# A change to a kernel

A Trainium2 kernel in raw Bass. Each change is traced through the code before it is run; then its result is given, and at the end why.

## The inputs

From the reference program:

~~~python
D_MODEL = 1024
BATCH = 1
SEQ = 256
DEPTH = 1
GRID_W = 64
CTX_LEN = 256
MIX_WIDTH = D_MODEL
POOL_WIDTH = MIX_WIDTH // 2
N_POOL_GROUPS = 4
POOL_GROUP_DIM = POOL_WIDTH // N_POOL_GROUPS
POOL_WINDOWS = (2, 4, 8, 16)
ATTN_WIDTH = MIX_WIDTH - POOL_WIDTH
N_HEADS = 8
HEAD_DIM = ATTN_WIDTH // N_HEADS
NA_KH = 8
NA_KW = 16
NA_QB = 16
NA_KB = 32
NA_NCB = GRID_W // NA_QB
D_FF = 4 * D_MODEL
N_MOD = 6
EPS = 1e-6
CHUNK = 64
A_HEADS = D_MODEL // 128
A_HEAD_DIM = 64
A_LEFT_CHUNKS = 8
A_BAND = A_LEFT_CHUNKS + 1
A_MAX_REL = 128
B_HEADS = D_MODEL // 128
B_Q_LORA = D_MODEL // 4
B_KV_LORA = D_MODEL // 8
B_NOPE = 64
B_ROPE = 32
B_V_DIM = 64
B_QK_DIM = B_NOPE + B_ROPE
ROPE_THETA = 10000.0
Q_BLOCK = 128
A_WIDTH = A_HEADS * A_HEAD_DIM
B_WIDTH = B_HEADS * B_V_DIM
D_MIX = A_WIDTH + B_WIDTH
IN_COLS = 3 * A_WIDTH + B_Q_LORA + B_KV_LORA + B_ROPE
D_FF_2 = ((8 * D_MODEL // 3 + 127) // 128) * 128
NEG_INF = -1e30
_drawn_inputs = setup_inputs
def setup_inputs(seed=0):
    out = dict(first_inputs(seed))
    for name, value in second_inputs(seed + 1).items():
        if name != "x":
            out[name + "_2"] = value
    return out
def setup_inputs(seed=0):
    import zlib
    import numpy as np
    out = dict(_drawn_inputs(seed))
    spreads = {}
    factors = {'rpb': 8.0,
     'ffn1_norm_2': 2.842,
     'mix_norm_2': 4.282,
     'a_q_norm_2': 8.0,
     'a_k_norm_2': 8.0,
     'b_q_lat_norm_2': 8.0,
     'b_kv_lat_norm_2': 6.834,
     'b_q_nope_norm_2': 8.0,
     'b_q_rope_norm_2': 8.0,
     'b_k_nope_norm_2': 8.0,
     'b_k_rope_norm_2': 8.0,
     'ffn2_norm_2': 2.886}
    for name, (base, spread) in spreads.items():
        noise = np.random.default_rng([zlib.crc32(name.encode()), seed]).standard_normal(out[name].shape)
        drawn = base * np.exp(spread * noise) if base else spread * noise
        out[name] = __import__('jax').numpy.asarray(drawn.astype(out[name].dtype))
    for name, factor in factors.items():
        out[name] = (out[name] * factor).astype(out[name].dtype)
    return out
~~~

## The kernel

This version passes the check below. Parts that the changes do not touch are left out, as marked.

~~~python
from contextlib import ExitStack
import numpy as np
import concourse.bass as bass
from concourse import mybir
F32 = mybir.dt.float32
F32R = mybir.dt.float32r
ALU = mybir.AluOpType
ACT = mybir.ActivationFunctionType
AX_X = mybir.AxisListType.X
P = 128
D = 1024
KT = D // P
L = 256
FM = 32
F2 = 22
EPS = 1e-6
# ... lines 17 to 42 left out
def stream_plan():
# ... lines 44 to 63 left out
    def ffn(a):
        for what, f in mlp_order(F2, FFN_LAG):
            if what == "up" and f < 2:
                s.extend((a + "_rows", 2 * f + j, 1024, "H") for j in range(2))
            elif what == "up":
                s.append((a + "_gate", f - 2, 1024, "H"))
                s.append((a + "_up", f - 2, 1024, "H"))
            else:
                s.append((a + "_down", f, 1024, "H"))
# ... lines 73 to 82 stand in the diff
def build(nc, t):
    with ExitStack() as ctx:
        def sb(name, shape, dt=F32):
            return ctx.enter_context(nc.sbuf_tensor(name, shape, dt))
        def sem(name):
            return ctx.enter_context(nc.semaphore(name))
# ... lines 89 to 93 left out
        T = sb("T", [P, 2, KT, 512], F32R)
        Th, Tl = T[:, 0], T[:, 1]
# ... lines 96 to 99 left out
        sc = [sb(f"sc{i}", [P, 512]) for i in range(3)]
        PT = [sb(f"PT{i}", [P, 4, L]) for i in range(2)]
        big_at = nc.sbuf_base
        big = sb("big", [P, 11776])
        st = sb("st", [P, 1152])
        ones = sb("ones", [P, P])
        ps = [ctx.enter_context(nc.psum_tensor(f"ps{i}", [P, 512], F32)) for i in range(8)]
        def col(name, a=0, b=None):
            at, n = COLS[name]
            return cols[:, at + a:at + (n if b is None else b)]
        stat_at = [0]
        def stat(n):
            a = stat_at[0]
            stat_at[0] += n
            assert stat_at[0] <= 1152
            return st[:, a:a + n]
        ident = col("ident")
# ... lines 117 to 123 left out
        NK = 416
# ... lines 125 to 127 left out
        dT = PT[0]
        inv = big[:, 10400:11424].rearrange("p (g w) -> p g w", g=4)
        acc = big[:, 1024:2048]
        flat = [PT[i][:, :, :].rearrange("p a b -> p (a b)") for i in range(2)]
        srcs = [x[:, 0, :], x[:, 1, :], cx[:, 0, :], cx[:, 1, :]]
        dsts = [xn[:, 0, :], xn[:, 1, :], cx[:, 0, :], cx[:, 1, :]]
# ... lines 134 to 140 stand in the diff
            return buf[:, 2 * i:2 * i + 2, :].rearrange("p a b -> p (a b)")
        qTa = big[:, 0:1024].rearrange("p (a b) -> p a b", a=4)
        kTa = big[:, 1024:2048].rearrange("p (a b) -> p a b", a=4)
        Va = big[:, 2048:3072].rearrange("p (a b) -> p a b", a=2)
        qTb = big[:, 3072:5120].rearrange("p (a b) -> p a b", a=8)
        kTb = big[:, 5120:7168].rearrange("p (a b) -> p a b", a=8)
# ... lines 147 to 153 stand in the diff
        sq = [G1[:, 0:512], G1[:, 512:1024]]
        qln = [junk[0][:, 0:384], junk[1][:, 0:384]]
        mask = col("mask").rearrange("p (t w) -> p t w", t=2)
        half, idle = stat(8), stat(1)
# ... lines 158 to 164 stand in the diff
        krn, gq8 = stat(64), stat(1)
        lat_s, lat_v, lat_r = stat(6), stat(6), stat(6)
        qk_s, qk_v, qk_r = ([stat(8) for _ in range(4)] for _ in range(3))
        qh_s, qh_v, qh_r = ([stat(8) for _ in range(4)] for _ in range(3))
        kh_s, kh_v, kh_r = ([stat(4) for _ in range(4)] for _ in range(3))
        plan = stream_plan()
        H = [n for n, c in enumerate(plan) if c[3] == "H"]
# ... lines 172 to 174 left out
        CH = {plan[n][0:2]: h for h, n in enumerate(H)}
# ... lines 176 to 179 left out
        blocks = [(3072 + 2048 * i, 4096 + 2048 * i) for i in range(4)] + [(8192, 9216), (0, 1024), (2048, 10240),
# ... lines 181 to 190 left out
        def lead(h):
            n = h
            while n + 1 < NH and PREV[n + 1] < h:
                n += 1
            return n
# ... lines 196 to 198 left out
        s_cols, s_late, s_x, s_cx, s_inv, s_b1, s_bA, s_g1, s_g2, s_gp, s_out = (
            sem("s_" + n) for n in ("cols", "late", "x", "cx", "inv", "b1", "bA", "g1", "g2", "gp", "out"))
        s_hi, s_lo, s_used, s_msum, s_whole = (sem("s_" + n) for n in ("hi", "lo", "used", "msum", "whole"))
        s_half, s_const, s_silz, s_silu, s_sc1b, s_rowA, s_rowD, s_rowT, s_mod, s_ss1, s_v, s_rs, s_xn = (
            sem("s_" + n) for n in ("half", "const", "silz", "silu", "sc1b", "rowA", "rowD", "rowT", "mod", "ss1", "v",
                                    "rs", "xn"))
        s_xTp, s_xTa, s_Th1, s_T1 = (sem("s_" + n) for n in ("xTp", "xTa", "Th1", "T1"))
        s_uz, s_u, s_q, s_k, s_vv, s_pwz, s_win, s_poolp, s_pTh, s_pTl = (
            sem("s_" + n) for n in ("uz", "u", "q", "k", "vv", "pwz", "win", "poolp", "pTh", "pTl"))
# ... lines 208 to 215 stand in the diff
        s_mra, s_mrd, s_hrP, s_hra, s_hrd, s_ra, s_sum, s_si, s_fd, s_ha, s_hl = (
            sem("s_" + n) for n in ("mra", "mrd", "hrP", "hra", "hrd", "ra", "sum", "si", "fd", "ha", "hl"))
        s_rot, s_gq8, s_latsq, s_latv, s_latr, s_lat, s_lT, s_lTh, s_lTl = (
            sem("s_" + n) for n in ("rot", "gq8", "latsq", "latv", "latr", "lat", "lT", "lTh", "lTl"))
        s_kr, s_qr, s_qksq, s_qks, s_qkv, s_qkr, s_qkn, s_qkT, s_qkTa, s_va = (
            sem("s_" + n) for n in ("kr", "qr", "qksq", "qks", "qkv", "qkr", "qkn", "qkT", "qkTa", "va"))
        s_qhsq, s_qhs, s_qhv, s_qhr, s_qhn, s_khsq, s_khs, s_khv, s_khr, s_khn, s_vb, s_thP, s_thA = (
            sem("s_" + n) for n in ("qhsq", "qhs", "qhv", "qhr", "qhn", "khsq", "khs", "khv", "khr", "khn", "vb", "thP",
                                    "thA"))
# ... lines 225 to 233 stand in the diff
        QB, KB, VB, LB = [4, 5], [6, 7], [4, 5], [6, 7]
        AHEAD_B = [[4, 5], [4, 5], LB, [4, 5]]
# ... lines 236 to 247 stand in the diff
            return 12 + 2 * (b - 2) + i + 1
        def rs_at(b, i, which):
# ... lines 250 to 264 left out
        def xt(k, off, i):
            return (Th[:, k, off + i * P:off + (i + 1) * P], Tl[:, k, off + i * P:off + (i + 1) * P])
# ... lines 267 to 273 left out
        def bias2(h, i, n):
            j = 8 * i + h
            return arena[:, j * L:j * L + n] if h < 8 else mask[:, i, 0:n]
        def pairs(u):
            return u.rearrange("p (j c) -> p j c", c=2)
        def twice(u):
            return u.unsqueeze(2).broadcast_to([P, u.shape[1], 2])
        def wide(u, heads, c0):
            v = u[:, :, c0:c0 + 16]
            return v.broadcast_to([P, 8, 16]) if heads == 1 else v
        block = ctx.enter_context(nc.Block())
        @block.sync
# ... lines 286 to 292 stand in the diff
                if n == CH_AT["w_in_q", 0]:
                    e.dma_start(cx, t["ctx"].rearrange("(i p) d -> p i d", p=P)).then_inc(s_cx, 16)
                    e.dma_start(big[:, 10400:11424], t["invcnt"].partition_broadcast(P)).then_inc(s_inv, 16)
# ... lines 296 to 330 left out
        def _(e):
# ... lines 332 to 346 left out
            def rotate(i, src, cos, sin, heads, dst, s, n0):
                a, b = (u[:, 0:heads, :] for u in rab)
                e.tensor_tensor(a, src, cos[:, i, :].unsqueeze(1).broadcast_to([P, heads, 32]), ALU.mult).then_inc(s, 1)
                e.tensor_tensor(b, src, sin[:, i, :].unsqueeze(1).broadcast_to([P, heads, 32]), ALU.mult).then_inc(s, 1)
                e.wait_ge(s, n0 + 2)
                e.tensor_tensor(dst[:, :, 64:80], wide(a, heads, 0), wide(b, heads, 16), ALU.subtract).then_inc(s, 1)
                e.tensor_tensor(dst[:, :, 80:96], wide(b, heads, 0), wide(a, heads, 16), ALU.add).then_inc(s, 1)
                e.wait_ge(s, n0 + 4)
# ... lines 355 to 357 left out
            e.tensor_tensor(lat_r, lat_v, half[:, 0:6], ALU.pow).then_inc(s_latr, 1)
            e.wait_ge(s_rot, 4)
# ... lines 360 to 374 stand in the diff
            scales(3)
            for i in range(2):
# ... lines 377 to 380 left out
        def _(e):
            split_at = [0]
            def split(upto):
                while split_at[0] <= min(upto, NH - 1):
                    h = split_at[0]
                    n, w = H[h], plan[H[h]][2]
                    e.wait_ge(s_raw[n % RAW], lands(n))
                    if PREV[h] >= 0:
                        e.wait_ge(s_used, PREV[h] + 1)
# ... lines 390 to 396 stand in the diff
                        e.wait_ge(s_pv, 16)
                    e.activation(HI[SLOT[h]][:, 0:w], raw[n % RAW][:, 0:w], ACT.Copy).then_inc(s_hi, 1)
                    split_at[0] += 1
# ... lines 400 to 408 left out
            def load_table(fn):
                e.wait_ge(s_half, 1)
                if tables[0]:
                    e.wait_ge(s_table, tables[0])
                tables[0] += 1
                e.activation(idle, half[:, 0:1], fn).then_inc(s_table, 1)
# ... lines 415 to 487 left out
            def near_attention():
                for n in range(11):
# ... lines 490 to 495 left out
                    if n < 8:
                        for hh in range(2):
# ... lines 498 to 500 left out
                            e.activation(u, u, ACT.Exp, bias=nsm[:, j:j + 1], scale=-1.0,
                                         accum_out=nsr[:, j:j + 1]).then_inc(s_nexp, 1)
                    m = n - 1
                    if 0 <= m < 8:
# ... lines 505 to 509 left out
                        e.activation(PT1[2 * m % 4], ps[2][:, :], ACT.Copy).then_inc(s_npa, 1)
# ... lines 511 to 513 left out
                        split(CH["w_out", n - 3])
# ... lines 515 to 541 stand in the diff
                    e.wait_ge(s_xadd, x_n(b, i, n))
# ... lines 543 to 555 left out
            def turned(b, i, k0, k1):
                gain, banks, here = GAIN[b], TURN_B[b][i], slice(i * P, (i + 1) * P)
                for k in range(k0, k1):
                    src = ps[banks[k % 4]][:, 0:P]
# ... lines 560 to 663 left out
            for i in range(2):
                for n, (c0, c1) in enumerate(((0, 256), (256, 384), (384, 416))):
                    if 3 * i + n >= 2:
                        e.wait_ge(s_latsq, 3 * i + n - 1)
                    e.activation(sq[(3 * i + n) % 2][:, 0:c1 - c0], ps[LB[i]][:, c0:c1], ACT.Square,
                                 accum_out=lat_s[:, 3 * i + n:3 * i + n + 1]).then_inc(s_latsq, 1)
            for j in range(4):
                split(lead(CH["w_in2_q", j]))
            for c, g in ((0, col("g_ql", 0, 1)), (1, col("g_ql", 1, 2)), (2, col("g_kvl"))):
                e.wait_ge(s_lT, c + 1)
                e.activation(Th[:, c, L:], ps[c][:, 0:L], ACT.Copy, scale=g).then_inc(s_lTh, 1)
            def qk_squares(p, banks, h):
# ... lines 676 to 682 stand in the diff
            def qk_turned(p, banks, dst, g):
                for i in range(2):
                    e.wait_ge(s_qkT, 2 * p + i + 1)
                    e.activation(dst[:, :, i * P:(i + 1) * P], ps[banks[i]][:, :].rearrange("p (a q) -> p a q", a=4),
# ... lines 687 to 748 stand in the diff
            swiglu(2, "ffn2")
            split(NH - 1)
            for i in range(2):
                if i == 0:
                    e.wait_ge(s_part, 5)
                else:
                    e.wait_ge(s_used, NH)
# ... lines 756 to 761 left out
        def _(e):
# ... lines 763 to 777 left out
            def split(upto):
                while split_at[0] <= min(upto, NH - 1):
                    h = split_at[0]
                    n, w = H[h], plan[H[h]][2]
                    while sum_at[0] < len(M) and M[sum_at[0]] < n:
                        sum_mod()
                    e.wait_ge(s_hi, h + 1)
                    e.tensor_tensor(LO[SLOT[h]][:, 0:w], raw[n % RAW][:, 0:w], HI[SLOT[h]][:, 0:w],
                                    ALU.subtract).then_inc(s_lo, 1)
                    split_at[0] += 1
# ... lines 788 to 930 left out
            e.scalar_tensor_tensor(out=A2, in0=sc2, scalar=1.0, in1=col("g_mlp"), op0=ALU.add,
                                   op1=ALU.mult).then_inc(s_A2, 1)
# ... lines 933 to 975 stand in the diff
                e.wait_ge(squares, count)
                e.tensor_scalar(bv[:, q:q + 1], bs[:, 2 * q:2 * q + 1], bs[:, 2 * q + 1:2 * q + 2], EPS, ALU.add,
                                ALU.add).then_inc(s_v, 1)
# ... lines 979 to 1129 left out
            def qk_scales(p):
                for i in range(2):
                    m = 2 * p + i
                    e.wait_ge(s_qksq, m + 1)
                    e.tensor_reduce(qk_s[m], sq[i][:, :].rearrange("p (h d) -> p h d", h=8), AX_X,
                                    ALU.add).then_inc(s_qks, 1)
                    e.wait_ge(s_qks, m + 1)
                    e.tensor_scalar(qk_v[m], qk_s[m], 1 / 64, EPS, ALU.mult, ALU.add).then_inc(s_qkv, 1)
            def qk_scaled(p, banks):
                for i in range(2):
                    m = 2 * p + i
                    e.wait_ge(s_qkr, m + 1)
                    if p:
                        e.wait_ge(s_qkT, i + 1)
                    e.tensor_tensor(qn[i].rearrange("p (h d) -> p h d", h=8),
                                    ps[banks[i]][:, :].rearrange("p (h d) -> p h d", h=8),
                                    qk_r[m].unsqueeze(2).broadcast_to([P, 8, 64]), ALU.mult).then_inc(s_qkn, 1)
            def q_sums(i, n):
                m = 2 * i + n
                o = sq[m % 2][:, 0:384].rearrange("p (h d) -> p h d", h=4)
                s, v = qh_s[m], qh_v[m]
                e.wait_ge(s_qhsq, m + 1)
                e.tensor_reduce(s[:, 0:4], o[:, :, 0:64], AX_X, ALU.add).then_inc(s_qhs, 1)
                e.tensor_reduce(s[:, 4:8], o[:, :, 64:96], AX_X, ALU.add).then_inc(s_qhs, 1)
                e.wait_ge(s_qhs, 2 * m + 2)
                e.tensor_scalar(v[:, 0:4], s[:, 0:4], 1 / 64, EPS, ALU.mult, ALU.add).then_inc(s_qhv, 1)
                e.tensor_scalar(v[:, 4:8], s[:, 4:8], 1 / 32, EPS, ALU.mult, ALU.add).then_inc(s_qhv, 1)
            def q_scaled(i, n):
                m = 2 * i + n
                r, src = qh_r[m], ps[FB[i][n]][:, 0:384].rearrange("p (h d) -> p h d", h=4)
# ... lines 1160 to 1209 stand in the diff
            h = boundary(3)
            swiglu(2, "ffn2")
# ... lines 1212 to 1229 left out
        def _(e):
# ... lines 1231 to 1373 left out
            def near_attention():
                e.wait_ge(s_mcol, 1)
                for n in range(10):
# ... lines 1377 to 1407 left out
                    if 0 <= m < 8:
# ... lines 1409 to 1416 left out
                        for c, v in ((0, 2), (1, 3), (2, i), (3, 1 - i)):
                            r = slice(e0, e0 + 32) if c == 3 else slice(0, P)
                            for hh in range(2):
                                hd = 2 * hp + hh
                                mm = e.matmul(ps[6][64 * hh:64 * hh + 64, m % 4 * P:m % 4 * P + P],
# ... lines 1422 to 1434 left out
                for k in (2, 3):
                    out_first("w_out", k)
# ... lines 1437 to 1481 stand in the diff
                tstat(CH[name, k], ACCB, lhs, 512, k == 0, k == 7).then_inc(s_used, 1)
            def out_first(name, k):
                return tstat(CH[name, k], [ACCB[0]], [[xt(k, L, 0)]], 512, k == 0, k == 7)
            def out_second(name, k):
                tstat(CH[name, k], [ACCB[1]], [[xt(k, L, 1)]], 512, k == 0, k == 7).then_inc(s_used, 1)
# ... lines 1487 to 1602 left out
            def by_row(name, banks, js):
                for j in js:
                    lhs = [[xt(2 * j + i, 0, 0), xt(2 * j + i, 0, 1)] for i in range(2)]
                    tstat(CH[name, j], [[b] for b in banks], lhs, 512, j == 0, j == 3).then_inc(s_used, 1)
            def qk_turned(p, banks):
                for i in range(2):
                    e.wait_ge(s_qkn, 2 * p + i + 1)
                    for a in range(4):
                        m = e.transpose(ps[banks[i]][:, a * P:(a + 1) * P], qn[i][:, a * P:(a + 1) * P], ident)
                    m.then_inc(s_qkT, 1)
            by_row("w_in2_q", QB, range(4))
            e.wait_ge(s_lat, 6)
            for c in range(3):
# ... lines 1616 to 1671 stand in the diff
            second(0)
# ... lines 1673 to 1777 left out
~~~

## The check

Each version is built for the chip and then run in the instruction-level simulator with its race detector on. The run must end, and the outputs must be finite and agree with the reference within bounds. A version can fail by a data race, a semaphore race, a deadlock, NaN or inf, wrong values, a read of memory that it has not written, or a refusal by the build. The simulator fills memory that was never written with NaN and refuses most reads of bytes that still belong to an earlier tile. The race detector takes semaphore waits and drains, with what follows from them, as order. Queue order serves between TensorE's matmuls and transposes, except in the row-tile case below; on another engine it does not order a compute instruction's write after an earlier compute instruction's read, whatever the distance. It also counts as data races, when nothing orders them, two engines on one PSUM bank and 32-partition quadrant, reads included; two matmuls from different row tiles of one tiling mode into one bank and quadrant; and two Pool instructions in which different Q7 cores both read or both write the same 16 partitions, the cores being counted from each operand's start partition. A wait on an engine's compute instruction covers its earlier compute instructions. Most reads of SBUF or PSUM bytes last written under another tensor's name are refused, padding included.

## Change 1, to the kernel above

~~~diff
--- before.py
+++ after.py
@@ -73,10 +73,8 @@
     ffn("ffn1")
     s.extend(("w_in2_l", j, 832, "H") for j in range(4))
     s.extend(("w_in2_q", j, 1024, "H") for j in range(4))
-    s.extend(("w_in2_k", j, 1024, "H") for j in range(4))
-    s.extend(("w_uq", j, 768, "H") for j in range(2))
-    s.extend(("w_in2_v", j, 1024, "H") for j in range(4))
-    s.append(("w_ukv", 0, 1024, "H"))
+    k, v = ([("w_in2_" + name, j, 1024, "H") for j in range(4)] for name in "kv")
+    s += k[0:1] + [("w_uq", j, 768, "H") for j in range(2)] + k[1:] + v[0:2] + [("w_ukv", 0, 1024, "H")] + v[2:]
     s.extend(("w_out2", k, 1024, "H") for k in range(8))
     ffn("ffn2")
     return s
@@ -134,7 +132,6 @@
         junk = [PT[1][:, 2 * i:2 * i + 2, :].rearrange("p a b -> p (a b)") for i in range(2)]
         bufs1 = [s[:, 0:NK] for s in sc] + [big[:, 8960 + NK * n:8960 + NK * (n + 1)] for n in range(3)]
         PT1 = [flat[n // 2][:, n % 2 * 512:n % 2 * 512 + 512] for n in range(4)]
-        bufs2 = [sc[n % 3][:, L * (n // 3):L * (n // 3 + 1)] for n in range(6)]
         fbuf = [PT[0][:, i, :] for i in range(4)]
         rbuf = [PT[1][:, i, :] for i in range(4)]
         def rows_of(buf, i):
@@ -147,7 +144,7 @@
         Vb = big[:, 7168:8192].rearrange("p (a b) -> p a b", a=2)
         qf = big[:, 8192:9728].rearrange("p (t h d) -> p t h d", t=2, h=8)
         kf = big[:, 9728:11264].rearrange("p (t h d) -> p t h d", t=2, h=8)
-        ropet = big[:, 11264:11520].rearrange("p (t h d) -> p t h d", t=1, h=8)[:, 0]
+        ropet = [u.rearrange("p (h d) -> p h d", h=8) for u in (big[:, 11264:11520], sc[2][:, 0:256])]
         cq, sq_t, ck, sk = (big[:, 11520 + 64 * i:11520 + 64 * (i + 1)].rearrange("p (t d) -> p t d", t=2)
                             for i in range(4))
         qn = [G2[:, 0:512], G2[:, 512:1024]]
@@ -158,7 +155,7 @@
         ss1, v1, r1 = stat(8), stat(4), stat(4)
         modc, A1, sc1b = stat(16), stat(16), stat(8)
         sh2, sc2, A2 = stat(8), stat(8), stat(8)
-        sm, sr, sri = ([stat(1) for _ in range(32)] for _ in range(3))
+        sm, sr, sri = (stat(32) for _ in range(3))
         nsm, nsr, nsi = stat(16), stat(16), stat(16)
         bs, bv, br = stat(32), stat(16), stat(16)
         rab = [stat(256).rearrange("p (h d) -> p h d", h=8), stat(256).rearrange("p (h d) -> p h d", h=8)]
@@ -208,8 +205,8 @@
         s_mrow, s_G, s_mcol, s_A2 = (sem("s_" + n) for n in ("mrow", "G", "mcol", "A2"))
         s_nsc, s_nadd, s_nexp, s_nrcp, s_nnrm, s_ntr, s_npa, s_npd, s_npv, s_noh, s_nol = (
             sem("s_" + n) for n in ("nsc", "nadd", "nexp", "nrcp", "nnrm", "ntr", "npa", "npd", "npv", "noh", "nol"))
-        s_sc, s_add, s_exp, s_rcp, s_nrm, s_tr, s_pta, s_ptd, s_pv, s_hdh, s_hdl = (
-            sem("s_" + n) for n in ("sc", "add", "exp", "rcp", "nrm", "tr", "pta", "ptd", "pv", "hdh", "hdl"))
+        s_sc, s_add, s_exp, s_rcp, s_nrm, s_tr, s_pt, s_pv, s_hdh, s_hdl = (
+            sem("s_" + n) for n in ("sc", "add", "exp", "rcp", "nrm", "tr", "pt", "pv", "hdh", "hdl"))
         s_part, s_sqp, s_gm, s_xadd, s_sqx, s_xnd, s_xna, s_tp, s_tTh, s_tfa, s_tfd, s_tTl, s_ahead = (
             sem("s_" + n) for n in ("part", "sqp", "gm", "xadd", "sqx", "xnd", "xna", "tp", "tTh", "tfa", "tfd",
                                     "tTl", "ahead"))
@@ -225,9 +222,8 @@
         s_fm, s_fa, s_fv = (sem("s_" + n) for n in ("fm", "fa", "fv"))
         s_table = sem("s_table")
         WIN = [3, 7, 12, 18]
-        ATT = dict(n=32, tiles=(128, 256), heads=16, bufs=bufs2)
-        LAG = 4
-        SB = [4, 5]
+        STEPS = 16
+        SB, TURN, OUT = [6, 7], 4, 5
         ROT = [4, 5, 6, 7]
         FB = [[0, 1], [2, 3]]
         ACCB = [[0, 1], [2, 3]]
@@ -236,12 +232,10 @@
         TURN_B = [[[0, 1, 6, 7], [0, 1, 2, 3]], [[0, 1, 6, 7], [0, 1, 2, 3]], [[0, 1, 4, 5], [0, 1, 2, 3]],
                   [[0, 1, 6, 7], [0, 1, 2, 3]]]
         N_AHEAD = [512, 512, 416, 512]
-        def by_dve(m):
-            return m % 3 == 2
-        def pta_n(m):
-            return (m + 1) - (m + 1) // 3
-        def ptd_n(m):
-            return (m + 1) // 3
+        OUT_SPLIT = [6, 7, 8, 9, 10, 11, 12, 13]
+        def step(n):
+            pair, i = divmod(n, 2)
+            return pair, i, i + 1, sc[n % 3][:, 0:2 * P * (i + 1)].rearrange("p (h k) -> p h k", h=2)
         def rs_n(b, i, which):
             if b < 2:
                 return 4 + 4 * b + 2 * i + which + 1
@@ -286,7 +280,7 @@
         def _(e):
             row = t["rows"]
             e.dma_start(cols[:, 0:EARLY], t["cols"][:, 0:EARLY]).then_inc(s_cols, 16)
-            n_g1, n_gp3, n_bA = H[16], H[CH["ffn1_gate", 0]] + 8, H[CH["w_uq", 0]]
+            n_g1, n_gp3, n_bA = H[16], H[CH["ffn1_gate", 0]] + 8, H[CH["w_in2_k", 2]]
             for n, (name, j, w, kind) in enumerate(plan):
                 if n == 0:
                     e.dma_start(x[:, :, :], t["x"].rearrange("(i p) d -> p i d", p=P)).then_inc(s_x, 16)
@@ -360,15 +354,21 @@
             for i in range(2):
                 e.wait_ge(s_lat, 3 * i + 3)
                 rotate(i, krn[:, 32 * i:32 * i + 32].unsqueeze(1), ck, sk, 1, kf[:, i], s_kr, 4 * i)
-            for m in range(4):
+            def qk_roots(m):
                 e.wait_ge(s_qkv, m + 1)
                 e.tensor_tensor(qk_r[m], qk_v[m], half[:, 0:8], ALU.pow).then_inc(s_qkr, 1)
+            def q_rotated(i):
+                e.wait_ge(s_qhn, 4 * i + 4)
+                rotate(i, ropet[i], cq, sq_t, 8, qf[:, i], s_qr, 4 * i)
+            qk_roots(0)
+            qk_roots(1)
             for m in range(4):
                 e.wait_ge(s_qhv, 2 * m + 2)
                 e.tensor_tensor(qh_r[m], qh_v[m], half[:, 0:8], ALU.pow).then_inc(s_qhr, 1)
-            for i in range(2):
-                e.wait_ge(s_qhn, 4 * i + 4)
-                rotate(i, ropet, cq, sq_t, 8, qf[:, i], s_qr, 4 * i)
+            q_rotated(0)
+            qk_roots(2)
+            qk_roots(3)
+            q_rotated(1)
             for m in range(4):
                 e.wait_ge(s_khv, m + 1)
                 e.tensor_tensor(kh_r[m], kh_v[m], half[:, 0:4], ALU.pow).then_inc(s_khr, 1)
@@ -390,7 +390,7 @@
                     if h == EXT2:
                         e.wait_ge(s_thP, 8)
                     if h == EXT2 + 1:
-                        e.wait_ge(s_sc, 16)
+                        e.wait_ge(s_sc, 8)
                     if h == EXT2 + 2:
                         e.wait_ge(s_pv, 8)
                     if h == EXT2 + 3:
@@ -515,27 +515,24 @@
             near_attention()
             split(CH["w_out", 7])
             def attention(fill):
-                A = ATT
-                nb = len(A["bufs"])
-                for n in range(A["n"] + LAG + 1):
-                    m = n - LAG
-                    if 0 <= m < A["n"] and not by_dve(m):
-                        hd, i = divmod(m, 2)
-                        nt = A["tiles"][i] // P
+                for n in range(STEPS + 3):
+                    m = n - 2
+                    if 0 <= m < STEPS:
+                        w = 2 * P * step(m)[2]
                         e.wait_ge(s_tr, m + 1)
-                        if hd >= 2:
-                            e.wait_ge(s_pv, hd - 1)
-                        e.activation(PT[hd % 2][:, 0:nt, i * P:(i + 1) * P],
-                                     ps[6][:, 0:nt * P].rearrange("p (c q) -> p c q", c=nt), ACT.Copy).then_inc(s_pta, 1)
-                    m = n - LAG - 1
-                    if m >= 0 and m % 4 == 3:
-                        hd = m // 2
-                        e.wait_ge(s_pv, hd + 1)
-                        e.activation(Th[:, hd // 2, L:], ps[7][:, 0:L], ACT.Copy).then_inc(s_hdh, 1)
-                    if n < A["n"]:
-                        u = A["bufs"][n % nb][:, 0:A["tiles"][n % 2]]
-                        e.wait_ge(s_add, n + 1)
-                        e.activation(u, u, ACT.Exp, bias=sm[n], scale=-1.0, accum_out=sr[n]).then_inc(s_exp, 1)
+                        if m >= 4:
+                            e.wait_ge(s_pv, m - 3)
+                        e.activation(PT1[m % 4][:, 0:w], ps[TURN][:, 0:w], ACT.Copy).then_inc(s_pt, 1)
+                    if n >= 4 and n % 2 == 0:
+                        pair = n // 2 - 2
+                        e.wait_ge(s_pv, n - 2)
+                        e.activation(Th[:, pair, L:], ps[OUT][:, pair % 2 * L:(pair % 2 + 1) * L], ACT.Copy).then_inc(s_hdh, 1)
+                    if n < STEPS:
+                        for hh in range(2):
+                            j, u = 2 * n + hh, step(n)[3][:, hh, :]
+                            e.wait_ge(s_add, j + 1)
+                            e.activation(u, u, ACT.Exp, bias=sm[:, j:j + 1], scale=-1.0,
+                                         accum_out=sr[:, j:j + 1]).then_inc(s_exp, 1)
                     fill(n)
             def scale_squares(b, i):
                 for n in range(2):
@@ -676,7 +673,7 @@
                 e.wait_ge(s_used, h + 1)
                 for i in range(2):
                     if p:
-                        e.wait_ge(s_qks, i + 1)
+                        e.wait_ge(s_qhs, 8)
                     else:
                         e.wait_ge(s_latsq, 6)
                     e.activation(sq[i][:, :], ps[banks[i]][:, :], ACT.Square).then_inc(s_qksq, 1)
@@ -687,62 +684,64 @@
                                  ACT.Copy, scale=g).then_inc(s_qkTa, 1)
             def q_squares(i, n):
                 m = 2 * i + n
-                e.wait_ge(s_qks, 4)
+                e.wait_ge(s_used, CH["w_uq", 1] + 1)
+                e.wait_ge(s_qks, 2)
                 if m >= 2:
                     e.wait_ge(s_qhs, 2 * (m - 2) + 2)
                 e.activation(sq[m % 2][:, 0:384], ps[FB[i][n]][:, 0:384], ACT.Square).then_inc(s_qhsq, 1)
-            qk_squares(0, QB, CH["w_in2_q", 3])
-            for j in range(4):
-                split(lead(CH["w_in2_k", j]))
-            load_table(ACT.Exp)
-            e.wait_ge(s_gq8, 1)
-            qk_turned(0, QB, qTa, gq8)
-            qk_squares(1, KB, CH["w_in2_k", 3])
-            split(lead(CH["w_uq", 1]))
-            split(lead(CH["w_in2_v", 0]))
-            e.wait_ge(s_used, CH["w_uq", 1] + 1)
-            q_squares(0, 0)
-            q_squares(0, 1)
-            split(lead(CH["w_in2_v", 1]))
-            qk_turned(1, KB, kTa, col("g_ak"))
-            q_squares(1, 0)
-            q_squares(1, 1)
-            split(lead(CH["w_in2_v", 3]))
-            e.wait_ge(s_used, CH["w_in2_v", 3] + 1)
-            for i in range(2):
-                e.activation(Va[:, i, :], ps[VB[i]][:, :], ACT.Copy).then_inc(s_va, 1)
-            split(lead(CH["w_in2_v", 3] + 1))
+            def k_squares(m):
+                i, c = divmod(m, 2)
+                src = ps[FB[i][c]][:, :].rearrange("p (h d) -> p h d", h=4)
+                e.wait_ge(s_used, CH["w_ukv", 0] + 1)
+                if m >= 2:
+                    e.wait_ge(s_khs, m - 1)
+                else:
+                    e.wait_ge(s_qks, 4)
+                e.activation(sq[m % 2][:, 0:256].rearrange("p (h d) -> p h d", h=4), src[:, :, 0:64],
+                             ACT.Square).then_inc(s_khsq, 1)
+                e.activation(Vb[:, i, c * 256:(c + 1) * 256].rearrange("p (h d) -> p h d", h=4), src[:, :, 64:128],
+                             ACT.Copy).then_inc(s_vb, 1)
             def heads_turned(dst, g, n0, m):
                 i, n = divmod(m, 2)
                 e.wait_ge(s_thP, n0 + m + 1)
                 e.activation(dst[0:96, 4 * n:4 * n + 4, i * P:(i + 1) * P],
                              ps[FB[i][n]][0:96, :].rearrange("p (h q) -> p h q", h=4), ACT.Copy,
                              scale=cols[0:96, COLS[g][0]:COLS[g][0] + 1]).then_inc(s_thA, 1)
+            qk_squares(0, QB, CH["w_in2_q", 3])
+            split(lead(CH["w_in2_k", 0]))
+            split(lead(CH["w_uq", 0]))
+            load_table(ACT.Exp)
+            split(lead(CH["w_uq", 1]))
+            for m in range(4):
+                q_squares(*divmod(m, 2))
+            split(lead(CH["w_in2_k", 1]))
+            split(lead(CH["w_in2_k", 2]))
+            e.wait_ge(s_gq8, 1)
+            qk_turned(0, QB, qTa, gq8)
+            split(lead(CH["w_in2_k", 3]))
+            qk_squares(1, KB, CH["w_in2_k", 3])
+            split(lead(CH["w_in2_v", 0]))
+            split(lead(CH["w_in2_v", 1]))
+            k_squares(0)
+            k_squares(1)
+            qk_turned(1, KB, kTa, col("g_ak"))
+            k_squares(2)
+            k_squares(3)
             def fill2(n):
-                for m, at in enumerate((2, 3, 5, 6)):
-                    if n == at:
-                        heads_turned(qTb, "g_bq", 0, m)
-                if n == 7:
-                    split(lead(CH["w_ukv", 0]))
-                for m in range(4):
-                    i, c = divmod(m, 2)
-                    if n == 9 + m:
-                        src = ps[FB[i][c]][:, :].rearrange("p (h d) -> p h d", h=4)
-                        e.wait_ge(s_used, CH["w_ukv", 0] + 1)
-                        if m >= 2:
-                            e.wait_ge(s_khs, m - 1)
-                        else:
-                            e.wait_ge(s_qhs, 2 * (m + 2) + 2)
-                        e.activation(sq[m % 2][:, 0:256].rearrange("p (h d) -> p h d", h=4), src[:, :, 0:64],
-                                     ACT.Square).then_inc(s_khsq, 1)
-                        e.activation(Vb[:, i, c * 256:(c + 1) * 256].rearrange("p (h d) -> p h d", h=4),
-                                     src[:, :, 64:128], ACT.Copy).then_inc(s_vb, 1)
-                    if n == 11 + m:
-                        heads_turned(kTb, "g_bk", 4, m)
-                for at, k in ((17, 4), (19, 5), (21, 6), (25, 7)):
+                if n == 1:
+                    e.wait_ge(s_used, CH["w_in2_v", 3] + 1)
+                    for i in range(2):
+                        e.activation(Va[:, i, :], ps[VB[i]][:, :], ACT.Copy).then_inc(s_va, 1)
+                if 2 <= n < 4:
+                    heads_turned(kTb, "g_bk", 0, 2 * n - 4)
+                    heads_turned(kTb, "g_bk", 0, 2 * n - 3)
+                if 4 <= n < 6:
+                    heads_turned(qTb, "g_bq", 4, 2 * n - 8)
+                    heads_turned(qTb, "g_bq", 4, 2 * n - 7)
+                for k, at in enumerate(OUT_SPLIT):
                     if n == at:
                         split(CH["w_out2", k])
-                if n == 32:
+                if n == STEPS:
                     load_table(ACT.Silu)
             attention(fill2)
             h = boundary(3)
@@ -933,43 +932,35 @@
             mod_row_full(0, G1, s_g1, 16)
             split(CH["w_out", 7])
             def attention(fill):
-                A = ATT
-                nb = len(A["bufs"])
-                for n in range(A["n"] + LAG + 1):
-                    m = n - LAG
-                    if 0 <= m < A["n"] and by_dve(m):
-                        hd, i = divmod(m, 2)
-                        nt = A["tiles"][i] // P
-                        e.wait_ge(s_tr, m + 1)
-                        if hd >= 2:
-                            e.wait_ge(s_pv, hd - 1)
-                        e.tensor_copy(PT[hd % 2][:, 0:nt, i * P:(i + 1) * P],
-                                      ps[6][:, 0:nt * P].rearrange("p (c q) -> p c q", c=nt)).then_inc(s_ptd, 1)
-                    m = n - LAG - 1
-                    if m >= 0 and m % 4 == 3:
-                        k = m // 4
-                        e.wait_ge(s_hdh, k + 1)
-                        e.tensor_tensor(Tl[:, k, L:], ps[7][:, 0:L], Th[:, k, L:], ALU.subtract).then_inc(s_hdl, 1)
-                    if n < A["n"]:
-                        hd, i = divmod(n, 2)
-                        w = A["tiles"][i]
-                        u = A["bufs"][n % nb][:, 0:w]
-                        scale = 1.0 if hd < 8 else float(96 ** -0.5)
+                for n in range(STEPS + 3):
+                    if n < STEPS:
+                        pair, i, blocks, u = step(n)
+                        w = P * blocks
+                        scale = 1.0 if pair < 4 else float(96 ** -0.5)
                         e.wait_ge(s_sc, n + 1)
-                        if n >= nb:
-                            e.wait_ge(s_tr, n - nb + 1)
+                        if n >= 3:
+                            e.wait_ge(s_tr, n - 2)
                         if n == 0:
                             e.wait_ge(s_bA, 16)
-                        e.tensor_tensor_reduce(out=u, in0=ps[SB[n % 2]][:, 0:w], in1=bias2(hd, i, w), scale=-scale,
-                                               scalar=3e38, op0=ALU.add, op1=ALU.min,
-                                               accum_out=sm[n]).then_inc(s_add, 1)
+                        if n == 2:
+                            e.wait_ge(s_qr, 8)
+                        for hh in range(2):
+                            j = 2 * n + hh
+                            e.tensor_tensor_reduce(out=u[:, hh, :], in0=ps[SB[n % 2]][:, hh * w:(hh + 1) * w],
+                                                   in1=bias2(2 * pair + hh, i, w), scale=-scale, scalar=3e38, op0=ALU.add,
+                                                   op1=ALU.min, accum_out=sm[:, j:j + 1]).then_inc(s_add, 1)
                     m = n - 1
-                    if 0 <= m < A["n"]:
-                        u = A["bufs"][m % nb][:, 0:A["tiles"][m % 2]]
-                        e.wait_ge(s_exp, m + 1)
-                        e.reciprocal(sri[m], sr[m]).then_inc(s_rcp, 1)
+                    if 0 <= m < STEPS:
+                        u, r = step(m)[3], sri[:, 2 * m:2 * m + 2]
+                        e.wait_ge(s_exp, 2 * m + 2)
+                        e.reciprocal(r, sr[:, 2 * m:2 * m + 2]).then_inc(s_rcp, 1)
                         e.wait_ge(s_rcp, m + 1)
-                        e.tensor_scalar(u, u, sri[m], None, ALU.mult).then_inc(s_nrm, 1)
+                        e.tensor_tensor(u, u, r.unsqueeze(2).broadcast_to([P, 2, u.shape[2]]), ALU.mult).then_inc(s_nrm, 1)
+                    if n >= 4 and n % 2 == 0:
+                        pair = n // 2 - 2
+                        e.wait_ge(s_hdh, pair + 1)
+                        e.tensor_tensor(Tl[:, pair, L:], ps[OUT][:, pair % 2 * L:(pair % 2 + 1) * L], Th[:, pair, L:],
+                                        ALU.subtract).then_inc(s_hdl, 1)
                     fill(n)
             def sum_of_squares(b, i, which, squares, count):
                 q = rs_at(b, i, which)
@@ -1160,50 +1151,48 @@
                 e.wait_ge(s_qhr, m + 1)
                 e.tensor_tensor(qf[:, i, 4 * n:4 * n + 4, 0:64], src[:, :, 0:64],
                                 r[:, 0:4].unsqueeze(2).broadcast_to([P, 4, 64]), ALU.mult).then_inc(s_qhn, 1)
-                if i:
-                    e.wait_ge(s_qr, 4)
-                e.tensor_tensor(ropet[:, 4 * n:4 * n + 4, :], src[:, :, 64:96],
+                e.tensor_tensor(ropet[i][:, 4 * n:4 * n + 4, :], src[:, :, 64:96],
                                 r[:, 4:8].unsqueeze(2).broadcast_to([P, 4, 32]), ALU.mult).then_inc(s_qhn, 1)
+            def k_sums(m):
+                e.wait_ge(s_khsq, m + 1)
+                e.tensor_reduce(kh_s[m], sq[m % 2][:, 0:256].rearrange("p (h d) -> p h d", h=4), AX_X,
+                                ALU.add).then_inc(s_khs, 1)
+                e.wait_ge(s_khs, m + 1)
+                e.tensor_scalar(kh_v[m], kh_s[m], 1 / 64, EPS, ALU.mult, ALU.add).then_inc(s_khv, 1)
+            def k_scaled(m):
+                i, c = divmod(m, 2)
+                e.wait_ge(s_khr, m + 1)
+                e.wait_ge(s_vb, m + 1)
+                e.tensor_tensor(kf[:, i, 4 * c:4 * c + 4, 0:64],
+                                ps[FB[i][c]][:, :].rearrange("p (h d) -> p h d", h=4)[:, :, 0:64],
+                                kh_r[m].unsqueeze(2).broadcast_to([P, 4, 64]), ALU.mult).then_inc(s_khn, 1)
             qk_scales(0)
-            for j in range(2):
-                split(lead(CH["w_in2_k", j]))
+            split(lead(CH["w_in2_k", 0]))
+            split(lead(CH["w_uq", 0]))
             qk_scaled(0, QB)
-            for j in range(2, 4):
-                split(lead(CH["w_in2_k", j]))
-            qk_scales(1)
             split(lead(CH["w_uq", 1]))
-            split(lead(CH["w_in2_v", 0]))
-            qk_scaled(1, KB)
-            q_sums(0, 0)
-            q_sums(0, 1)
-            split(lead(CH["w_in2_v", 1]))
-            q_sums(1, 0)
-            q_sums(1, 1)
-            split(lead(CH["w_in2_v", 2]))
+            for m in range(4):
+                q_sums(*divmod(m, 2))
+            split(lead(CH["w_in2_k", 1]))
             q_scaled(0, 0)
             q_scaled(0, 1)
-            split(lead(CH["w_in2_v", 3]))
-            split(lead(CH["w_in2_v", 3] + 1))
+            split(lead(CH["w_in2_k", 2]))
+            q_scaled(1, 0)
+            q_scaled(1, 1)
+            split(lead(CH["w_in2_k", 3]))
+            qk_scales(1)
+            split(lead(CH["w_in2_v", 0]))
+            split(lead(CH["w_in2_v", 1]))
+            qk_scaled(1, KB)
+            k_sums(0)
+            k_sums(1)
+            k_sums(2)
+            k_sums(3)
             def fill2(n):
-                if n < 2:
-                    q_scaled(1, n)
-                if n == 7:
-                    split(lead(CH["w_ukv", 0]))
-                for m in range(4):
-                    i, c = divmod(m, 2)
-                    if n == 9 + m:
-                        e.wait_ge(s_khsq, m + 1)
-                        e.tensor_reduce(kh_s[m], sq[m % 2][:, 0:256].rearrange("p (h d) -> p h d", h=4), AX_X,
-                                        ALU.add).then_inc(s_khs, 1)
-                        e.wait_ge(s_khs, m + 1)
-                        e.tensor_scalar(kh_v[m], kh_s[m], 1 / 64, EPS, ALU.mult, ALU.add).then_inc(s_khv, 1)
-                    if n == 10 + m:
-                        e.wait_ge(s_khr, m + 1)
-                        e.wait_ge(s_vb, m + 1)
-                        e.tensor_tensor(kf[:, i, 4 * c:4 * c + 4, 0:64],
-                                        ps[FB[i][c]][:, :].rearrange("p (h d) -> p h d", h=4)[:, :, 0:64],
-                                        kh_r[m].unsqueeze(2).broadcast_to([P, 4, 64]), ALU.mult).then_inc(s_khn, 1)
-                for at, k in ((17, 4), (19, 5), (21, 6), (25, 7)):
+                if 1 <= n < 3:
+                    k_scaled(2 * n - 2)
+                    k_scaled(2 * n - 1)
+                for k, at in enumerate(OUT_SPLIT):
                     if n == at:
                         split(CH["w_out2", k])
             attention(fill2)
@@ -1437,45 +1426,58 @@
                 for k in (4, 5, 6):
                     e.wait_ge(s_nol, 2 * k - 7)
                     out_first("w_out", k)
-            def attention(score, v_of, fill):
-                A = ATT
-                nn = A["n"]
-                for n in range(nn + LAG + 1):
-                    m = n - LAG
-                    if 0 <= m < nn:
-                        u, nt = A["bufs"][m % len(A["bufs"])], A["tiles"][m % 2] // P
+            def attention(fill):
+                def score(n, hh):
+                    pair, i, blocks, _ = step(n)
+                    w = P * blocks
+                    o = ps[SB[n % 2]][:, hh * w:(hh + 1) * w]
+                    if pair < 4:
+                        r = slice(64 * hh, 64 * hh + 64)
+                        return e.matmul(o, qTa[r, pair, i * P:(i + 1) * P], kTa[r, pair, 0:w], start=True, stop=True)
+                    hd = 2 * pair + hh - 8
+                    return e.matmul(o, qTb[0:96, hd, i * P:(i + 1) * P], kTb[0:96, hd, 0:w], start=True, stop=True)
+                for n in range(STEPS + 3):
+                    if n == 0:
+                        e.wait_ge(s_qkTa, 4)
+                    if n == 8:
+                        e.wait_ge(s_thA, 8)
+                    if n < STEPS:
+                        if n >= 2:
+                            e.wait_ge(s_add, 2 * n - 2)
+                        score(n, 0)
+                    if n < 2:
+                        by_row("w_in2_v", VB, [2 + n])
+                    m = n - 2
+                    if 0 <= m < STEPS:
+                        _, _, blocks, u = step(m)
                         e.wait_ge(s_nrm, m + 1)
-                        if m == 0:
-                            e.wait_ge(s_qkTa, 4)
-                        elif by_dve(m - 1):
-                            e.wait_ge(s_ptd, ptd_n(m - 1))
+                        if m:
+                            e.wait_ge(s_pt, m)
                         else:
-                            e.wait_ge(s_pta, pta_n(m - 1))
-                        for c in range(nt):
-                            i = e.transpose(ps[6][:, c * P:(c + 1) * P], u[:, c * P:(c + 1) * P], ident)
-                        i.then_inc(s_tr, 1)
-                    m = n - LAG - 1
-                    if m >= 0 and m % 2 == 1:
-                        hd = m // 2
-                        r0, nk = 64 * (hd % 2), A["tiles"][1] // P
-                        e.wait_ge(s_pta, pta_n(m))
-                        e.wait_ge(s_ptd, ptd_n(m)) if ptd_n(m) else None
-                        if hd == 0:
                             e.wait_ge(s_va, 2)
-                        if hd == 8:
+                        for c in range(blocks):
+                            for hh in range(2):
+                                mm = e.transpose(ps[TURN][:, (2 * c + hh) * P:(2 * c + hh + 1) * P],
+                                                 u[:, hh, c * P:(c + 1) * P], ident)
+                        mm.then_inc(s_tr, 1)
+                    if n < STEPS:
+                        score(n, 1).then_inc(s_sc, 1)
+                    m = n - 3
+                    if 0 <= m < STEPS:
+                        pair, _, blocks, _ = step(m)
+                        e.wait_ge(s_pt, m + 1)
+                        if m == 8:
                             e.wait_ge(s_vb, 4)
-                        if hd % 2 == 0 and hd:
-                            e.wait_ge(s_hdl, hd // 2)
-                        for c in range(nk):
-                            q0 = 0 if c * P < A["tiles"][0] else P
-                            i = e.matmul(ps[7][r0:r0 + 64, q0:L], v_of(hd, c), PT[hd % 2][:, c, q0:L], start=(c == 0),
-                                         stop=(c == nk - 1), skip_group_check=True)
-                        i.then_inc(s_pv, 1)
-                    if n < nn:
-                        hd, i = divmod(n, 2)
-                        if n >= 2:
-                            e.wait_ge(s_add, n - 1)
-                        score(hd, i, ps[SB[n % 2]][:, 0:A["tiles"][i]]).then_inc(s_sc, 1)
+                        if m >= 2 and m % 2 == 0:
+                            e.wait_ge(s_hdl, m // 2)
+                        for c in range(blocks):
+                            for hh in range(2):
+                                hd = (2 * pair + hh) % 8
+                                mm = e.matmul(ps[OUT][64 * hh:64 * hh + 64, m % 4 * P:(m % 4 + 1) * P],
+                                              (Va if pair < 4 else Vb)[:, c, 64 * hd:64 * hd + 64],
+                                              PT1[m % 4][:, (2 * c + hh) * P:(2 * c + hh + 1) * P], start=(c == 0),
+                                              stop=(c == blocks - 1))
+                        mm.then_inc(s_pv, 1)
                     fill(n)
             def out_whole(name, k):
                 lhs = [[xt(k, L, 0), xt(k, L, 1)]]
@@ -1616,56 +1618,44 @@
                 for i in range(2):
                     m = e.transpose(ps[c][:, i * P:(i + 1) * P], qln[i][:, c * P:(c + 1) * P], ident)
                 m.then_inc(s_lT, 1)
-            by_row("w_in2_k", KB, range(4))
-            qk_turned(0, QB)
+            by_row("w_in2_k", KB, range(1))
             e.wait_ge(s_lTl, 3)
             for k in range(2):
                 tstat(CH["w_uq", k], FB, [[xt(k, L, 0), xt(k, L, 1)]], 384, k == 0, k == 1).then_inc(s_used, 1)
+            by_row("w_in2_k", KB, range(1, 3))
+            qk_turned(0, QB)
+            by_row("w_in2_k", KB, range(3, 4))
             e.wait_ge(s_qkTa, 2)
             by_row("w_in2_v", VB, range(2))
+            e.wait_ge(s_qhn, 8)
+            tstat(CH["w_ukv", 0], FB, [[xt(2, L, 0), xt(2, L, 1)]], 512, True, True).then_inc(s_used, 1)
             qk_turned(1, KB)
-            by_row("w_in2_v", VB, range(2, 4))
-            def score2(hd, i, o):
-                w = ATT["tiles"][i]
-                if hd == 0:
-                    e.wait_ge(s_qkTa, 4)
-                    e.wait_ge(s_va, 2)
-                if hd == 8:
-                    e.wait_ge(s_thA, 8)
-                if hd < 8:
-                    r0 = 64 * (hd % 2)
-                    return e.matmul(o, qTa[r0:r0 + 64, hd // 2, i * P:(i + 1) * P], kTa[r0:r0 + 64, hd // 2, 0:w],
-                                    start=True, stop=True)
-                return e.matmul(o, qTb[0:96, hd - 8, i * P:(i + 1) * P], kTb[0:96, hd - 8, 0:w], start=True, stop=True)
-            def heads_turned(src, i, n):
+            def heads_turned(src, m):
+                i, n = divmod(m, 2)
                 for hd in range(4):
-                    m = e.transpose(ps[FB[i][n]][0:96, hd * P:(hd + 1) * P], src[:, i, 4 * n + hd, :], ident)
-                m.then_inc(s_thP, 1)
+                    mm = e.transpose(ps[FB[i][n]][0:96, hd * P:(hd + 1) * P], src[:, i, 4 * n + hd, :], ident)
+                mm.then_inc(s_thP, 1)
             def fill2(n):
-                for m, at in enumerate((2, 3, 5, 6)):
-                    if n == at:
-                        e.wait_ge(s_qhn, 4 * (m // 2) + 4)
-                        e.wait_ge(s_qr, 4 * (m // 2) + 4)
-                        heads_turned(qf, *divmod(m, 2))
-                if n == 7:
-                    e.wait_ge(s_thA, 4)
-                    tstat(CH["w_ukv", 0], FB, [[xt(2, L, 0), xt(2, L, 1)]], 512, True, True).then_inc(s_used, 1)
-                for m in range(4):
-                    if n == 11 + m:
-                        e.wait_ge(s_khn, 2 * (m // 2) + 2)
-                        e.wait_ge(s_kr, 4 * (m // 2) + 4)
-                        e.wait_ge(s_vb, m + 1)
-                        heads_turned(kf, *divmod(m, 2))
-                for at, k in ((17, 0), (19, 1)):
+                if 2 <= n < 4:
+                    for m in (2 * n - 4, 2 * n - 3):
+                        e.wait_ge(s_khn, m + 1)
+                        e.wait_ge(s_kr, 8)
+                        heads_turned(kf, m)
+                if 4 <= n < 6:
+                    for m in (2 * n - 8, 2 * n - 7):
+                        e.wait_ge(s_qr, 8)
+                        e.wait_ge(s_thA, m + 1)
+                        heads_turned(qf, m)
+                for at, k in ((8, 0), (9, 1)):
                     if n == at:
                         e.wait_ge(s_thA, 8)
                         e.wait_ge(s_hdl, k + 1)
                         out_whole("w_out2", k)
-                for at, k in ((21, 2), (25, 3), (28, 4), (29, 5), (33, 6)):
+                for at, k in ((10, 2), (11, 3), (13, 4), (15, 5), (17, 6)):
                     if n == at:
                         e.wait_ge(s_hdl, k + 1)
                         out_first("w_out2", k)
-            attention(score2, lambda hd, c: (Va if hd < 8 else Vb)[:, c, (hd % 8) * 64:(hd % 8 + 1) * 64], fill2)
+            attention(fill2)
             boundary(3, first_out("w_out2", s_hdl, 8), second_out("w_out2", s_hdl, 8))
             first, second = swiglu(2, "ffn2")
             first().then_inc(s_part, 1)
~~~

### Trace

1. Hunks in order.
- Plan becomes k0, uq0, uq1, k1, k2, k3, v0, v1, ukv, v2, v3.
- `bufs2` goes.
- `ropet` becomes two buffers, the second `sc[2][:, 0:256]`.
- `sm, sr, sri` become three `stat(32)`.
- `s_pta`, `s_ptd` merge into `s_pt`.
- 16 steps of two heads: `SB` 6, 7, `TURN` 4, `OUT` 5, `OUT_SPLIT`.
- `n_bA` moves to k2.
- Pool: roots and rotations interleaved.
- `EXT2 + 1` waits `s_sc` 8.
- ScalarE attention rewritten on `PT1`, banks 4, 5.
- `qk_squares(1)` waits `s_qhs` 8.
- ScalarE prologue reordered, `k_squares`, new `fill2`.
- VectorE attention rewritten.
- VectorE prologue reordered, `k_sums`, `k_scaled`.
- TensorE attention rewritten, two scores per bank.
- TensorE prologue and `fill2` reordered.

2. Space and indices. `sm`, `sr` and `sri` take 96 columns of `st` before and after; one semaphore fewer. `step(n)` is 256 or 512 wide, within `sc` and one bank.

3. `EXT2` waits. `s_sc` 8 is steps 0–7, pairs 0–3, the last reads of `qTa`, `kTa`. `s_pv` now counts steps: 8 ends `Va`, 16 follows the last reads of `qTb`, so the unchanged constants still fit. `s_thP` still totals 8. The value of `EXT2` is left out.

4. `sq`. Writers on ScalarE in order, after the `s_latsq` squares: `qk_squares(0)` behind `s_latsq` 6; `q_squares` behind `s_qks` 2, and for m = 2, 3 `s_qhs` 2, 4; `qk_squares(1)` behind `s_qhs` 8; `k_squares` 0, 1 behind `s_qks` 4, and 2, 3 behind `s_khs` 1, 2. Each overwrite from `q_squares` on follows the reduce that read the buffer.

5. `ropet[1]`. VectorE writes `sc[2][:, 0:256]` whole in `q_scaled(1, 0..1)`; Pool reads it behind `s_qhn` 8. Can step 2 overwrite it early? `if n == 2: e.wait_ge(s_qr, 8)` closes that. The removed `s_qr` 4 wait guarded the shared buffer, which no longer exists; `rab` stays guarded by `wait_ge(s, n0 + 4)`. Earlier users of `sc[2]` are left out.

6. Banks 0–3. uq waits `s_lTl` 3. `q_scaled` m waits `s_qhr` m+1, which follows ScalarE's square of that bank. ukv waits `s_qhn` 8. `k_scaled` m waits `s_vb` m+1, ScalarE's last read. The `kf` transposes wait `s_khn` m+1 and `s_kr` 8; the `qf` transposes wait `s_thA` m+1 and `s_qr` 8; ScalarE waits `s_thP` 1–4 then 5–8 in matching order. `out_whole` waits `s_thA` 8. One engine per bank at every point.

7. Bank 4. v0 waits `s_qkTa` 2. v2, v3 land at n = 0, 1; ScalarE copies `Va` behind `s_used` v3+1. Transpose m = 0 waits `s_va` 2, m = 1 waits `s_pt` 1, m = 15 waits `s_pt` 15. The copy waits `s_tr` m+1 and, for `PT1[m % 4]`, `s_pv` m−3: m = 4 waits 1, the reader of `PT1[0]`. `PT1[2..3]` overlay `qln`, whose transposes precede every `s_tr` increment on TensorE.

8. Bank 5. n = 4: pair 0, `s_pv` 2 is steps 0, 1, columns 0:256. VectorE follows by `s_hdh` 1; PV m = 2 waits `s_hdl` 1. n = 18: pair 7, `s_pv` 16, columns 256:512. ScalarE's next read follows a PV that waited for `s_hdl`. The two open groups sit in partitions 0–63 and 64–127; the Trainium skill, "PSUM — Partial Sum Buffer", states that groups in different quadrants of a bank are independent. `Th[:, 0..2, L:]` is overwritten behind `s_pv`, after uq and ukv read it.

9. Score buffers. VectorE step n waits `s_sc` n+1 and `s_tr` n−2: n = 3 waits 1, the transposes of `sc[0]`. The reciprocal waits `s_exp` 2m+2. `score(n, 0)` waits `s_add` 2n−2: n = 2 waits 2, both reads of bank 6; n = 15 waits 28, the end of step 13. n = 0 waits `s_qkTa` 4, freeing banks 6, 7; n = 8 waits `s_thA` 8; PV m = 8 waits `s_vb` 4.

10. Cycles. In the prologue `split(lead(h))` needs only chunks before h consumed. ScalarE gives `s_qkTa` 2 before the v splits. VectorE's `qk_scaled(1)` precedes `k_sums(2)`, so the chain `s_qkn` 4, `s_qkT` 4, `k_squares(2)` is open. Pool's `qk_roots(2)` needs `qk_scales(1)`, which waits on nothing later in Pool. `split(lead(v1))` must reach v3, three chunks ahead; `PREV` is left out, and the old order drew `w_out2` 0–3, four ahead, from `lead(ukv)`. In the loop, TensorE n needs `s_nrm` n−1 from VectorE trip n−1, which needs `s_sc` n and `s_exp` from ScalarE trip n−2. `fill2` at 8, 9, 10, 11, 13, 15, 17 needs `s_hdl` 1–7, raised at trips 4, 6, 8, 10, 12, 14, 16, with splits at 6–12 earlier each time. No cycle appears.

11. Row tiles. For n < 8, `score(n, 0)` reads partitions 0–63 and `score(n, 1)` partitions 64–127, both writing all quadrants of `ps[SB[n % 2]]`. The Trainium skill, "PSUM — Partial Sum Buffer", warns that two row tiles writing one bank and quadrant collide, also at different addresses. `score(n, 0)` carries no increment, and `s_nrm` n−1 and `s_pt` n−2 derive from earlier scores, so no semaphore orders the pair. What stands between them: `by_row("w_in2_v", VB, [2 + n])` at n = 0, 1, and two or four 128-row transposes at n = 2 to 7. All use the full array and write banks 4, 5. The Trainium skill, "TensorE: Matmul & The Clock Gate", states that matmuls start and end in program order and that overlap comes from differing row groups; a 128-row instruction shares row groups with both scores. Under the check's rule, queue order holds from the first score to the full instruction and from it to the second, neither link crossing row tiles of one mode. The pair is thus ordered through the middle instruction on all eight trips. Whether the detector chains the two links is not stated. `score(n, 1)` against `score(n + 2, 0)` is closed by `s_add`; from n = 8 both scores start at row 0.

12. Weighing. No certain fault was found in counts, banks, buffers or cycles. The riskiest new access is `score(n, 1)` into the bank of `score(n, 0)`, separated by `by_row("w_in2_v", VB, [2 + n])` and the `ps[TURN]` transposes; if that separation is not taken as order, a data race at n = 0 comes first. The forecast is a pass.

Verdict before the run: it passes the check (chance of passing: 62 in 100).

### Result

The version failed with a data race.

~~~text
PsumBankConflict: PSUM bank conflict (core 0): PE WRITE(ps6) and the earlier PE WRITE(ps6) both use PSUM bank 6, partitions 0-31, and nothing orders them: the earlier instruction is PE instruction #2975 and engine PE is only synchronized with PE instructions through #2974. PSUM collision: two Tensor Engine matmuls from different row tiles (stationary operands at SBUF partitions 0 and 64, tiling mode 64x128) write the same PSUM bank quadrant (partitions 0-127 and 0-127) without ordering. The PE array runs different row tiles of one tiling mode concurrently; on trn2 this is NRT error 1004 (PSUM_COLLISION) at 4 or more fp32 columns per matmul and silently wrong sums at 1-2 columns.
Prior Instruction I-8393 :  PE Matmult wait:S[s_qkTa]>=4 out=[dt.float32@ps6_set:[[512, 128], [1, 128]]] in=[dt.float32@big_set+1024:[[11776, 64], [1, 128]], dt.float32@big_set:[[11776, 64], [1, 128]]] start_tensor_calc=True stop_tensor_calc=True tile_size=(64, 128) tile_position=(0, 0) 
Current Instruction I-8407 :  PE Matmult out=[dt.float32@ps6_set+128:[[512, 128], [1, 128]]] in=[dt.float32@big_set+754688:[[11776, 64], [1, 128]], dt.float32@big_set+753664:[[11776, 64], [1, 128]]] start_tensor_calc=True stop_tensor_calc=True tile_size=(64, 128) tile_position=(64, 0)  update:S[s_sc]++1
~~~

## Trying a fix

Steps 11 and 12 named this pair: `score(0, 0)` and `score(0, 1)` in `ps6`, row tiles (0, 0) and (64, 0). PE is synchronized only through #2974; the earlier score is #2975. The full-array instruction between them is not counted as order, so `score(n, 1)` must wait for `score(n, 0)`'s own increment.

~~~diff
--- before.py
+++ after.py
@@ -206,6 +206,6 @@
         s_nsc, s_nadd, s_nexp, s_nrcp, s_nnrm, s_ntr, s_npa, s_npd, s_npv, s_noh, s_nol = (
             sem("s_" + n) for n in ("nsc", "nadd", "nexp", "nrcp", "nnrm", "ntr", "npa", "npd", "npv", "noh", "nol"))
-        s_sc, s_add, s_exp, s_rcp, s_nrm, s_tr, s_pt, s_pv, s_hdh, s_hdl = (
-            sem("s_" + n) for n in ("sc", "add", "exp", "rcp", "nrm", "tr", "pt", "pv", "hdh", "hdl"))
+        s_sch, s_sc, s_add, s_exp, s_rcp, s_nrm, s_tr, s_pt, s_pv, s_hdh, s_hdl = (
+            sem("s_" + n) for n in ("sch", "sc", "add", "exp", "rcp", "nrm", "tr", "pt", "pv", "hdh", "hdl"))
         s_part, s_sqp, s_gm, s_xadd, s_sqx, s_xnd, s_xna, s_tp, s_tTh, s_tfa, s_tfd, s_tTl, s_ahead = (
             sem("s_" + n) for n in ("part", "sqp", "gm", "xadd", "sqx", "xnd", "xna", "tp", "tTh", "tfa", "tfd",
@@ -1445,5 +1445,5 @@
                         if n >= 2:
                             e.wait_ge(s_add, 2 * n - 2)
-                        score(n, 0)
+                        score(n, 0).then_inc(s_sch, 1)
                     if n < 2:
                         by_row("w_in2_v", VB, [2 + n])
@@ -1462,4 +1462,5 @@
                         mm.then_inc(s_tr, 1)
                     if n < STEPS:
+                        e.wait_ge(s_sch, n + 1)
                         score(n, 1).then_inc(s_sc, 1)
                     m = n - 3
~~~

Each first score raises `s_sch` once, so count n + 1 proves that score complete before the other row tile starts. The wait depends only on earlier TensorE work and adds no cycle. The semaphore total returns to the passing version's. Across trips, `s_add` already orders each bank. The remaining risk is a later fault this stop hid, such as a `PREV` or `EXT2` wait in the new `OUT_SPLIT` order. A pass is more likely. Chance of passing: 80 in 100.

The patched version passed the check.

The pass confirms that an increment on `score(n, 0)`, awaited before `score(n, 1)`, orders the pair. Neither version was run on a chip, so the runs do not show whether the unpatched pair, with full-array instructions in between, would collide there. It cures the fault, but adds more order than needed from n = 8, where both scores start at row 0. "must wait for `score(n, 0)`'s own increment" is too strong: a wait on a later TensorE increment, such as `s_tr` n − 1 from n = 2, or separate banks, would also serve.

## Why change 1 failed

The check lets queue order serve between TensorE's matmuls and transposes, "except in the row-tile case below". The Trainium skill, "PSUM — Partial Sum Buffer", agrees: different row tiles may not access one bank at once, and software must synchronise them. In the passing kernel each step put one score, of one head and one query block, into a bank, banks alternated, and a bank's reuse waited `e.wait_ge(s_add, n - 1)`. A matmul's own increment fires on its completion, so the patch's wait on `s_sch` is a true order.

The trace in hindsight. Step 11 named the exact pair and noted that "no semaphore orders the pair", then closed it: "The pair is thus ordered through the middle instruction on all eight trips." It assumed that queue order chains through an intervening instruction, while admitting "Whether the detector chains the two links is not stated." The check counts two matmuls from different row tiles of one tiling mode into one bank and quadrant as a race when nothing orders them, and names no exception for matmuls or transposes in between; the first run confirmed that reading. Step 12 named the right first failure and still ranked the open question below a pass. The `s_add` counts of step 9 hold, but they order a bank across trips, not the two scores within one.

To carry over. When a change lets two matmuls from different row tiles of one tiling mode (here operands starting at partitions 0 and 64) write one PSUM bank and quadrant, look for a semaphore increment on the first, or on a later compute instruction of the same engine, and a wait covering it before the second, or for a drain between them. Other TensorE instructions issued in between did not count as order in this check.
